# A change to a kernel

A Trainium2 kernel in raw Bass. Each change is traced through the code before it is run; then its result is given, and at the end why.

## The inputs

From the reference program:

~~~python
D_MODEL = 1024
BATCH = 1
SEQ = 256
DEPTH = 2
PLE_DIM = 256
MIX_WIDTH = D_MODEL
RET_HEAD_DIM = 128
RET_HEADS = (MIX_WIDTH // 2) // RET_HEAD_DIM
RET_WIDTH = RET_HEADS * RET_HEAD_DIM
MOBA_HEAD_DIM = 128
MOBA_HEADS = (MIX_WIDTH - RET_WIDTH) // MOBA_HEAD_DIM
MOBA_WIDTH = MOBA_HEADS * MOBA_HEAD_DIM
SPLIT_SIZES = [RET_WIDTH] * 4 + [MOBA_WIDTH] * 4
IN_WIDTH = sum(SPLIT_SIZES)
RET_CHUNK = 128
MOBA_BLOCK = 256
MOBA_TOPK = 3
MOBA_Q_CHUNK = 64
N_BUCKETS = 32
MAX_DISTANCE = 2048
ROPE_THETA = 10000.0
EPS = 1e-6
NEG_INF = -1e30
N_EVEN = (DEPTH + 1) // 2
N_ODD = DEPTH // 2
N_VRES = max(N_EVEN - 1, 0)
MIX_HALF = D_MODEL // 2
RW_WIDTH = MIX_HALF
RW_HEAD_DIM = 64
RW_HEADS = RW_WIDTH // RW_HEAD_DIM
RW_DECAY_RANK = 64
RW_ICLR_RANK = 64
RW_GATE_RANK = 128
RW_VRES_RANK = 32
RW_SHIFT_COLS = 3 * RW_WIDTH + RW_DECAY_RANK + RW_ICLR_RANK + RW_GATE_RANK
RW_LN_EPS = 64e-5
POOL_WIDTH = MIX_HALF
POOL_WINDOWS = (2, 4, 8, 16)
POOL_GROUPS = len(POOL_WINDOWS)
def setup_inputs(seed=0):
    out = dict(first_inputs(seed))
    for name, value in second_inputs(seed + 1).items():
        if name != "x":
            out[name + "_2"] = value
    return out
def setup_inputs(seed=0):
    import zlib
    import numpy as np
    out = dict(_drawn_inputs(seed))
    spreads = {}
    factors = {'ret_norm_g': 3.928,
     'q_norm_g': 8.0,
     'k_norm_g': 8.0,
     'ple_norm_g': 3.144,
     'norm_mix_g_2': 4.44,
     'norm_ffn_g_2': 4.589,
     'rw_w2_2': 5.876,
     'rw_a0_2': 5.714,
     'rw_k_k_2': 53.288,
     'rw_k_a_2': 4.792,
     'rw_ln_g_2': 59.417,
     'rw_ln_b_2': 8.0,
     'pool_scale_2': 7.602,
     'da_q_norm_2': 44.338,
     'da_k_norm_2': 21.554,
     'da_lam_q1_2': 3.786,
     'da_lam_k1_2': 4.448,
     'da_lam_q2_2': 4.761,
     'da_lam_k2_2': 3.936,
     'da_subln_2': 64.0,
     's5_a_re_2': 64.0,
     's5_a_im_2': 64.0,
     's5_log_step_2': 64.0,
     's5_b_re_2': 64.0,
     's5_b_im_2': 64.0,
     's5_c_re_2': 64.0,
     's5_c_im_2': 64.0,
     'moe_b_group_2': 8.0,
     'moe_b_expert_2': 8.0}
    for name, (base, spread) in spreads.items():
        noise = np.random.default_rng([zlib.crc32(name.encode()), seed]).standard_normal(out[name].shape)
        drawn = base * np.exp(spread * noise) if base else spread * noise
        out[name] = jnp.asarray(drawn.astype(out[name].dtype))
    for name, factor in factors.items():
        out[name] = (out[name] * factor).astype(out[name].dtype)
    return out
~~~

## The kernel

This version passes the check below. Parts that the changes do not touch are left out, as marked.

~~~python
from contextlib import ExitStack
import numpy as np
import concourse.bass as bass
from concourse import mybir
P = 128
S = 256
TT = S // P
D = 1024
KT = D // P
HALF = 512
HT = HALF // P
DEPTH = 2
# ... lines 13 to 25 left out
NE = 32
NG = 4
CAP = 32
HID = 512
SLOTS = 6
# ... lines 31 to 48 left out
def t5_bucket(n):
# ... lines 50 to 52 left out
    return np.where(n < exact, n, np.minimum(large, BUCKETS - 1))
def shape_constants():
# ... lines 55 to 57 left out
    c["ident"] = np.eye(P)
    c["ones"] = np.ones((P, P))
    c["before"] = (p[:, None] < p[None, :]) * 1.0
    c["slots"] = np.tile(np.arange(CAP) + 1, (P, 2))
    c["order"] = np.tile(np.arange(NE) - NE, (P, 1))
    c["full"] = np.tile(CAP * np.arange(1, S // CAP), (P, 1))
# ... lines 64 to 66 left out
    half = 64
    inv = (10000.0 ** (-np.arange(half, dtype=np.float32) / half)).astype(np.float32)
    ang = t.astype(np.float32)[None, :] * np.tile(inv, 2)[:, None]
    first["cos"] = np.cos(ang)
    first["sin"] = np.sin(ang) * np.where(p < half, 1.0, -1.0)[:, None]
    lg = np.log1p(-np.power(2.0, -5.0 - np.arange(RH)))
    dec = np.zeros((P, RH, 3 * P))
    for h in range(RH):
        rel = t[None, :] - p[:, None]
        full = np.where(rel >= 0, np.exp(lg[h] * np.maximum(rel, 0)), 0.0) * P ** -0.5
# ... lines 77 to 105 left out
    causal = np.where(p[None, :] > p[:, None], NEG, 0.0)
# ... lines 107 to 111 left out
def packed(consts):
    where, at = {}, 0
    for k, v in consts.items():
        where[k] = (at, v.shape[1])
        at += v.shape[1]
    return np.ascontiguousarray(np.concatenate(list(consts.values()), axis=1)), where
# ... lines 118 to 141 left out
class Program:
    def __init__(self, nc, A, out, wheres, ctx):
# ... lines 144 to 146 left out
        self.ring = sb("weight_ring", [P, SLOTS, SW])
# ... lines 148 to 156 left out
        self.small = sb("small", [P, 512])
        self.banks = ctx.enter_context(nc.psum_tensor("banks", [P, 8 * 512], F32))
        self.ps = [self.banks[:, b * 512:(b + 1) * 512] for b in range(8)]
        self.landed = [nc.alloc_semaphore(f"weights_landed_{s}") for s in range(SLOTS)]
# ... lines 161 to 170 left out
        self.moe_landed = [[[nc.alloc_semaphore(f"moe{ly}_{pair}_landed_{j}") for j in range(SLOTS)]
# ... lines 172 to 197 left out
    def send(self, sp, upto):
        while self.sent < min(upto, self.limit):
            i = self.sent
            src, k, n = self.chunks[i]
            if i - SLOTS in self.free_when:
                sp.wait_ge(*self.free_when[i - SLOTS])
            at = self.slot(i)
            sp.dma_start(self.ring[:, at, 0:k * n], src).then_inc(self.landed[at], 16)
            self.sent += 1
    def slot(self, i):
        return (i + (TURNED if i >= self.turned_from else 0)) % SLOTS
    def chunk(self, pe, i):
        at = self.slot(i)
        pe.wait_ge(self.landed[at], 16 * sum(self.slot(j) == at for j in range(i + 1)))
# ... lines 212 to 215 left out
def stage_norm(g, name, gain, s_gain=None):
# ... lines 217 to 219 left out
    sm = g.small
    ident = g.con("ident")
    def act(eng):
        for tt in range(TT):
# ... lines 224 to 233 left out
        for tt in range(TT):
# ... lines 235 to 245 left out
    def pe(eng):
        eng.wait_ge(s_xs, TT)
        for b in range(4):
            for kk in range(2):
                for tt in range(TT):
                    k = 2 * b + kk
                    ins = eng.transpose(g.ps[b][:, kk * S + tt * P:kk * S + tt * P + P],
                                        g.xs[:, tt, k * P:(k + 1) * P], ident)
# ... lines 254 to 261 left out
        ins = pe.matmul(bank, lhsT[:, k, tt * P:(tt + 1) * P], w[:, k, n], start=(k == 0), stop=(k == k_all - 1))
# ... lines 263 to 268 left out
class TileNorm:
    def __init__(self, g, sems, k, at, gain, banks):
        self.g, self.gain, self.banks = g, gain, banks
        sm = g.small
# ... lines 273 to 277 left out
    def squares(self, act, tt, ch):
        half = slice(ch * HALF, (ch + 1) * HALF)
        j = 2 * tt + ch
        act.activation(self.g.xs[:, tt, half], self.g.x[:, tt, half], ACT.Square,
# ... lines 282 to 296 left out
    def transposes(self, pe, tt):
        pe.wait_ge(*self.s_xs(tt + 1))
        for b in range(2):
            if tt:
                pe.wait_ge(*self.s_hT(b + 1))
            for kk in range(4):
                k = 4 * b + kk
                ins = pe.transpose(self.g.ps[self.banks[b]][:, kk * P:(kk + 1) * P],
                                   self.g.xs[:, tt, k * P:(k + 1) * P], self.g.con("ident"))
# ... lines 306 to 336 left out
def first_layers(g):
    nc, A, ps = g.nc, g.A, g.ps
    ident = g.con("ident")
# ... lines 340 to 364 left out
    sm = g.small
# ... lines 366 to 392 left out
    UNITS = ((4, 0), (5, 0), (4, 1), (5, 1), (0, 0), (0, 1), (1, 0), (1, 1), (2, 0), (2, 1), (6, 0), (6, 1),
# ... lines 394 to 398 left out
    part = lambda j: (slice(None), j // 2, slice((j % 2) * HALF, (j % 2 + 1) * HALF))
    with nc.Block() as block:
        @block.sync
        def _(sp):
# ... lines 403 to 414 left out
            g.send(sp, SLOTS)
# ... lines 416 to 428 left out
            g.send(sp, SLOTS + 3)
            sp.wait_ge(*layer[0].pt2(1))
            sp.dma_start(ptok, A["p"][1, 0].rearrange("(a p) n -> p a n", p=P)).then_inc(s_tok[1], 16)
            g.send(sp, per * DEPTH + SLOTS)
        @block.scalar
        def _(act):
            def copy_out(q, u):
                ch, half = UNITS[u]
                bank = ps[UNIT_BANK[u]]
                act.wait_ge(*q.prj(u + 1))
                if ch == 2:
                    ins = act.copy(rv[:, half, :], bank)
                elif ch == 6:
                    ins = act.copy(mv[:, half, :], bank)
                elif ch == 3:
                    ins = act.activation(g.mixn[:, half, 0:HALF], bank, ACT.Silu)
                elif ch == 7:
                    ins = act.activation(g.mixn[:, half, HALF:D], bank, ACT.Silu)
                else:
                    ins = act.copy(mqk[:, half, (ch - 4) * HALF:(ch - 3) * HALF], bank)
# ... lines 449 to 477 left out
            for l in range(DEPTH):
# ... lines 479 to 503 left out
                for h in range(RH):
                    act.wait_ge(*q.mb(h + 1))
                    for tt in range(TT):
                        seg = slice(0, P) if tt == 0 else slice(P, 3 * P)
# ... lines 508 to 551 left out
        def _(dve):
# ... lines 553 to 564 left out
            def rotated(q, b):
# ... lines 566 to 569 left out
                lo, hi = slice(0, 64), slice(64, P)
# ... lines 571 to 687 left out
        def _(pe):
            def project(l, u):
                q = layer[l]
                ch, half = UNITS[u]
                bank = ps[UNIT_BANK[u]]
                w = g.chunk(pe, per * l + UNIT_CHUNK[u])
                if ch < 2:
                    for hh in range(2):
                        h = 2 * half + hh
# ... lines 697 to 699 left out
                else:
                    for k in range(KT):
                        ins = pe.matmul(bank, g.hT[:, k, half * P:(half + 1) * P], w[:, k, :],
                                        start=(k == 0), stop=(k == KT - 1))
                ins.then_inc(q.prj.sem, 1)
            def mix_transposes(q, tt):
                pe.wait_ge(*q.mix(tt + 1))
                for b in range(2):
                    for kk in range(4):
                        k = 4 * b + kk
                        ins = pe.transpose(ps[2 + b][:, kk * P:(kk + 1) * P], g.mixn[:, tt, k * P:(k + 1) * P], ident)
                    ins.then_inc(q.mt.sem, 1)
            def natural(l, chunk, lhsT, j, bank, sem):
                tt, ch = divmod(j, 2)
                project_natural(g, pe, per * l + chunk, lhsT, ps[bank], tt, slice(0, 512)).then_inc(sem, 1)
            def e_in(l, j):
                tt, ch = divmod(j, 2)
                project_natural(g, pe, per * l + 10, pT, ps[6 + ch], tt, slice(ch * HALF, (ch + 1) * HALF)).then_inc(layer[l].e.sem, 1)
            pe.wait_ge(s_res, 16)
            n_in[0].transposes(pe, 0)
            for l in range(DEPTH):
# ... lines 721 to 742 left out
                for kk in range(2):
                    for tt in range(TT):
                        ins = pe.transpose(ps[0][:, kk * S + tt * P:kk * S + tt * P + P], ptok[:, tt, kk * P:(kk + 1) * P], ident)
# ... lines 746 to 753 left out
                for b in range(4):
                    for hh in range(2):
                        for tt in range(TT):
                            j = 2 * b + hh
                            ins = pe.transpose(ps[b][:, hh * S + tt * P:hh * S + tt * P + P], mqk[:, tt, j * P:(j + 1) * P], ident)
# ... lines 759 to 774 left out
                for h in range(RH):
                    pe.wait_ge(*q.sT(h + 1))
                    hs = slice(h * P, (h + 1) * P)
# ... lines 778 to 787 left out
                for h in range(RH):
                    pe.wait_ge(*q.p(2 * h + 2))
                    for j in range(3):
                        ins = pe.transpose(ps[h][:, j * P:(j + 1) * P], pb[h][:, j * P:(j + 1) * P], ident)
# ... lines 792 to 795 left out
                for h in range(RH):
                    pe.wait_ge(*q.pT(h + 1))
                    hs = slice(h * P, (h + 1) * P)
# ... lines 799 to 836 left out
def even_layer(g, c0):
    nc, A, ps = g.nc, g.A, g.ps
    g.at = 0
    ident = g.con("ident")
# ... lines 841 to 869 left out
    sm = g.small
# ... lines 871 to 879 left out
    T, Z = blocks(hT_flat[:, 0:1024]), blocks(hT_flat[:, 1024:2048])
# ... lines 881 to 886 left out
    half = lambda ap, q: ap[:, q].rearrange("p a i t -> p (a i) t")
# ... lines 888 to 917 left out
    with nc.Block() as block:
# ... lines 919 to 955 left out
        def _(act):
# ... lines 957 to 1010 left out
            for q in range(2):
                act.wait_ge(s_T0, q + 1)
                act.copy(half(T, q), of_bank(2 + q)).then_inc(s_T0c, 1)
# ... lines 1014 to 1024 left out
            for lev in range(1, 6):
                for q in range(2):
                    act.wait_ge(s_Z, 2 * (lev - 1) + q + 1)
                    act.copy(half(Z, q), of_bank(q)).then_inc(s_Zc, 1)
# ... lines 1029 to 1059 left out
        def _(dve):
# ... lines 1061 to 1117 left out
            for j in range(8):
# ... lines 1119 to 1128 left out
                if j == 1:
                    dve.wait_ge(s_M, 2)
                    dve.wait_ge(s_gc, 2)
                    for p in range(2):
                        link(dve, TT_(half(TTr, p), half(Aab, p), mask8(con["lev0"]), ALU.mult))
                        TT_(half(TTr, p), half(TTr, p), mask8(con["eye"]), ALU.add).then_inc(s_in, 1)
            def masked(lev):
                for q in range(2):
                    if lev > 1:
                        dve.wait_ge(s_Z, 2 * (lev - 2) + q + 1)
                    TT_(half(off, q), half(Aab, q), mask8(con[f"lev{lev}"]), ALU.mult).then_inc(s_off, 1)
# ... lines 1140 to 1151 left out
            for lev in range(1, 6):
                if lev < 5:
                    masked(lev + 1)
                for q in range(2):
                    dve.wait_ge(s_T0c, q + 1)
                    if lev < 5:
                        dve.wait_ge(s_dT, 4 * (lev - 1) + 2 * q + 1)
                        mark(TT_(half(T, q), half(T, q), of_bank(2 + q), ALU.add))
                        dve.wait_ge(s_dT, 4 * (lev - 1) + 2 * q + 2)
                        TT_(half(TTr, q), half(TTr, q), of_bank(4 + q), ALU.add).then_inc(s_up, 1)
                        g.dve_steps.wait(dve)
                        dve.wait_ge(s_up, 2 * (lev - 1) + q + 1)
                    else:
                        dve.wait_ge(s_dT, 16 + q + 1)
                        TT_(half(T, q), half(T, q), of_bank(2 + q), ALU.add).then_inc(s_up, 1)
# ... lines 1167 to 1234 left out
        def _(pe):
            def project(u):
# ... lines 1237 to 1245 left out
                else:
                    ins = project_natural(g, pe, c0 + ch, g.hT, bank, u - 7, slice(0, 512))
# ... lines 1248 to 1283 left out
            for j, (left, right) in enumerate(((a, kk), (k, kk), (a, r), (k, r))):
# ... lines 1285 to 1289 left out
                for tt in range(TT):
                    for i in range(4):
                        for q in range(2):
                            for c2 in range(2):
                                p0, tk = slice(64 * q, 64 * q + 64), slice(tt * P + 64 * c2, tt * P + 64 * c2 + 64)
# ... lines 1295 to 1304 left out
            for tt in range(TT):
                for n in range(4):
                    ins = pe.transpose(ps[2 + tt][:, n * P:(n + 1) * P], v[:, n, tt * P:(tt + 1) * P], ident)
                ins.then_inc(s_vt, 1)
            for b in range(4):
                src, tt = (k, a)[b // 2], b % 2
                pe.wait_ge(s_M, 5 + b)
                for n in range(4):
                    ins = pe.transpose(ps[4 + b][:, n * P:(n + 1) * P], src[:, n, tt * P:(tt + 1) * P], ident)
                ins.then_inc(s_kt, 1)
            rows = [slice(64 * c2, 64 * c2 + 64) for c2 in range(2)]
            each = [(tt, i, c2) for tt in range(TT) for i in range(4) for c2 in range(2)]
            at = lambda tt, i: slice((4 * tt + i) * 64, (4 * tt + i) * 64 + 64)
            pe.wait_ge(s_vc, 2)
            for q in range(2):
                pe.wait_ge(s_in, q + 1)
                for tt, i, c2 in each:
                    ins = pe.matmul(ps[2 + q][rows[c2], at(tt, i)], TTr[rows[c2], q, tt, i, :], ident[rows[c2], rows[c2]],
# ... lines 1323 to 1334 left out
            for out, left in ((4, Aak), (6, Ark)):
                for tt in range(TT):
                    for h in range(8):
                        for c2 in range(2):
                            hs = slice(h * 64, (h + 1) * 64)
# ... lines 1340 to 1351 left out
            for lev in range(1, 6):
                for q in range(2):
# ... lines 1354 to 1358 left out
                    for tt, i, c2 in each:
                        ins = pe.matmul(ps[q][rows[c2], at(tt, i)], off[rows[c2], q, tt, i, :], T[rows[c2], q, tt, i, :],
# ... lines 1361 to 1375 left out
            for q in range(2):
                for tt in range(TT):
                    for i in range(4):
                        for c2 in range(2):
                            ins = pe.matmul(ps[2 * q + tt][rows[c2], i * P:(i + 1) * P], T[rows[c2], q, tt, i, :],
# ... lines 1381 to 1383 left out
            hs = [slice(h * 64, (h + 1) * 64) for h in range(8)]
# ... lines 1385 to 1391 left out
            for c in range(4):
                t, tt = rows[c % 2], c // 2
                tk = slice(c * CH, (c + 1) * CH)
# ... lines 1395 to 1423 left out
            def mix_transposes(tt):
                pe.wait_ge(s_mix, tt + 1)
                pe.wait_ge(s_yr, TT)
                for kt in range(4):
                    ins = pe.transpose(ps[4 + tt][:, kt * P:(kt + 1) * P], g.mixn[:, tt, kt * P:(kt + 1) * P], ident)
# ... lines 1429 to 1459 left out
class S5:
    def __init__(self, g, name):
# ... lines 1462 to 1476 left out
        names = ("t0", "th", "kk", "tmp", "turn", "sn", "cs", "rho", "rho_step", "lr", "li", "fr", "fi", "inv", "sq")
# ... lines 1478 to 1484 left out
        self.lam = g.small[:, 420:428]
        self.half_pi = g.small[:, 428:429]
def s5_parameters(g, s_free):
# ... lines 1488 to 1510 left out
    def constants(act):
# ... lines 1512 to 1517 left out
        act.activation(col["sn"], col["turn"], ACT.Sin, scale=SIN_SCALE).then_inc(s_pw, 1)
        g.act_steps.mark(act.activation(col["cs"], col["turn"], ACT.Abs))
# ... lines 1520 to 1527 left out
    def of_pool(pool):
        link, mark = g.pool_steps.link, g.pool_steps.mark
        TT, TS = pool.tensor_tensor, pool.tensor_scalar
        def turned(re, im, step, t0, th, kk, tmp, turn):
# ... lines 1532 to 1539 left out
            link(pool, TS(turn, th, 1.0 / TWO_PI, None, ALU.mult))
            link(pool, TS(turn, turn, 0.5, None, ALU.min))
            TS(turn, turn, -0.5, None, ALU.max).then_inc(s_th, 1)
# ... lines 1543 to 1546 left out
        turned(v.a_re, v.a_im, v.step, *(col[k] for k in ("t0", "th", "kk", "tmp", "turn")))
# ... lines 1548 to 1553 left out
        link(pool, TT(by_k(v.frac), tm, over(col["turn"]), ALU.mult))
# ... lines 1555 to 1604 left out
def odd_layer(g, c0):
    nc, A, ps, v = g.nc, g.A, g.ps, g.s5
    ident = g.con("ident")
# ... lines 1608 to 1611 left out
    sm = g.small
# ... lines 1613 to 1643 left out
    segs = (slice(0, P), slice(P, W3))
# ... lines 1645 to 1654 left out
    with nc.Block() as block:
# ... lines 1656 to 1876 left out
        def _(pe):
# ... lines 1878 to 1886 left out
            def project(j):
# ... lines 1888 to 1895 left out
                else:
                    ch, tt = (3, j - 6) if j >= 6 else (1 + j % 2, (j - 2) // 2)
                    ins = project_natural(g, pe, c0 + ch, g.hT, bank, tt, slice(0, 512))
# ... lines 1899 to 1901 left out
            for a in range(HT):
                pe.wait_ge(s_ev, a // 2 + 1)
                for r in range(2):
                    for j in range(STEP):
                        for i in range(4):
                            w = slice(32 * i, 32 * i + 32)
# ... lines 1908 to 1917 left out
            for a in range(HT):
                for d in range(STEP):
                    for i in range(4):
                        w = slice(32 * i, 32 * i + 32)
# ... lines 1922 to 1935 left out
            for b in range(4):
                pe.wait_ge(s_ge, b + 1)
                for kk in range(2):
                    for tt in range(TT):
                        j = 2 * b + kk
                        ins = pe.transpose(ps[b][:, kk * S + tt * P:kk * S + tt * P + P], qk[:, tt, j * P:(j + 1) * P], ident)
                ins.then_inc(s_qt, 1)
            def scores(h):
                if h >= 2:
                    pe.wait_ge(s_mk, h - 1)
                for m in range(2):
                    r = slice(DH * m, DH * m + DH)
# ... lines 1948 to 1974 left out
            for h in range(HT):
# ... lines 1976 to 1982 left out
                for j in range(3):
                    ins = pe.transpose(ps[4 + h % 2][:, j * P:(j + 1) * P], attn[h % 2][:, j * P:(j + 1) * P], ident)
# ... lines 1985 to 1988 left out
                hs = slice(h * P, (h + 1) * P)
# ... lines 1990 to 1997 left out
            for tt in range(TT):
                pe.wait_ge(s_on, tt + 1)
                for k in range(4):
                    ins = pe.transpose(ps[4 + tt][:, k * P:(k + 1) * P], g.mixn[:, tt, k * P:(k + 1) * P], ident)
# ... lines 2002 to 2016 left out
class Router:
    def __init__(self, g, ly):
# ... lines 2019 to 2023 left out
        self.sil, self.hid = sil_hid[:, 0:HID], sil_hid[:, HID:]
# ... lines 2025 to 2037 left out
        self.Pm = g.take(TT * 2 * CAP).rearrange("p (a e j) -> p a e j", a=TT, e=2)
        self.w1 = self.Pm.rearrange("p a e j -> p a (e j)")[:, :, 0:NE]
        self.Pg = g.take(TT * 4 * CAP).rearrange("p (a h e j) -> p a h e j", a=TT, h=2, e=2)
        self.PT = g.take(S)
        self.xg = g.take(KT * 2 * CAP).rearrange("p (k j) -> p k j", k=KT)
        self.hidT = g.take(4 * 2 * CAP).rearrange("p (f j) -> p f j", f=4)
# ... lines 2044 to 2046 left out
        sm = g.small
# ... lines 2048 to 2052 left out
        (self.s_sq, self.s_eps, self.s_rt, self.s_xs, self.s_tr, self.s_xT, self.s_wg, self.s_lg, self.s_lo, self.s_gd, self.s_ex,
         self.s_sel, self.s_rk, self.s_turns, self.s_pm, self.s_P, self.s_Pt, self.s_PTc) = sems
# ... lines 2055 to 2060 left out
    def squares(self, act, tt, ch):
        half, j = slice(ch * HALF, (ch + 1) * HALF), 2 * tt + ch
        act.wait_ge(self.s_x, j + 1)
        act.activation(self.g.xs[:, tt, half], self.g.x[:, tt, half], ACT.Square,
# ... lines 2065 to 2074 left out
    def exps(self, act):
        c2 = lambda at: self.g.small[:, at:at + 2]
# ... lines 2077 to 2096 left out
    def select(self, dve):
        g, ps, sm = self.g, self.g.ps, self.g.small
# ... lines 2099 to 2115 left out
        for tt in range(TT):
# ... lines 2117 to 2128 left out
    def shares(self, dve):
        link = self.g.dve_steps.link
        c2 = lambda at: self.g.small[:, at:at + 2]
# ... lines 2132 to 2138 left out
    def largest(self, dve):
        self.g.dve_steps.mark(dve.tensor_reduce(self.g.small[:, 330:331], self.g.ps[4][:, 128:128 + NE], AX.X, ALU.max))
    def count_turns(self, dve):
        g, sm, link = self.g, self.g.small, self.g.dve_steps.link
        more = S // CAP - 1
# ... lines 2144 to 2146 left out
    def gates(self, dve):
        c2 = lambda at: self.g.small[:, at:at + 2]
# ... lines 2149 to 2153 left out
    def keep_clock(self, pe, n):
        ident = self.g.con("ident")
        for _ in range(n):
            pe.matmul(self.g.ps[7][:, 0:P], ident, ident, start=True, stop=True)
    def x_transposes(self, pe, tt, ch):
# ... lines 2159 to 2161 left out
        for kk in range(4):
            k = 4 * ch + kk
            ins = pe.transpose(self.g.ps[6 + ch][:, kk * P:(kk + 1) * P], self.g.x[:, tt, k * P:(k + 1) * P], self.g.con("ident"))
# ... lines 2165 to 2175 left out
        g, ps, sel = self.g, self.g.ps, self.sel
# ... lines 2177 to 2180 left out
        before, ones = g.con("before"), g.con("ones")
# ... lines 2182 to 2190 left out
def expert_functions(g, ly, c0, router):
    nc, A, ps = g.nc, g.A, g.ps
    n_ = f"moe{ly}_"
    ident = g.con("ident")
    gcol, sil, hid, gate, rankm = router.gcol, router.sil, router.hid, router.gate, router.rankm
    Pm, Pg, PT, xg, hidT, y = router.Pm, router.Pg, router.PT, router.xg, router.hidT, router.y
    s_pm, s_P, s_Pt, s_PTc = router.s_pm, router.s_P, router.s_Pt, router.s_PTc
    extra = g.extra
    NP = NE // 2
    ring = moe_ring(g, c0)
    landed = g.moe_landed[ly]
    at_pair = ([[w] for w in ring], extra + [[ring[0]], [ring[1]]], [[ring[(j + 2) % SLOTS]] for j in range(SLOTS)])
    def up_w(where, j, e):
        parts = where[j]
        w = parts[e] if len(parts) == 2 else parts[0][:, e * 2048:(e + 1) * 2048]
        return w.rearrange("p (w k n) -> p w k n", w=2, k=2)
    def down_w(where, j):
        return where[j][0].rearrange("p (e f n) -> p e f n", e=2, f=2)
    s_G, s_xg, s_gu = g.sem(n_ + "gathered"), g.sem(n_ + "x_copied"), g.sem(n_ + "gate_up_quarters")
    s_sl, s_h, s_ht, s_hc = (g.sem(n_ + k) for k in ("silu", "hidden", "hidden_transposed", "hidden_copied"))
    s_da, s_dn, s_yc = (g.sem(n_ + k) for k in ("down_half", "down", "y_copied"))
    s_sub, s_add = g.sem(n_ + "ranks_lowered"), g.sem(n_ + "added")
    s_sum = [g.sem(n_ + f"summed_{b}") for b in range(4)]
    def turns(eng):
        eng.wait_ge(router.s_turns, 1)
        return eng.value_load(g.turns[0:1, 0:1], min_val=1, max_val=S // CAP)
    b_gu, b_dn, b_x, b_t = ps[4], ps[5], ps[6], ps[7]
# ... lines 2218 to 2222 left out
    def sync(sp):
        def released(j, n, more):
            sp.wait_ge(*((s_gu, n * 4 + (more * 4 + j - 3)) if j < 4 else ((s_da, s_dn)[j - 4], n + more)))
        def load(group, pair, j):
            for part, dst in enumerate(at_pair[group][j]):
                n = dst.shape[1]
                sp.dma_start(dst, A["moe_weights"][ly, pair, j][:, part * n:(part + 1) * n]).then_inc(landed[group][j], 16)
# ... lines 2230 to 2232 left out
        for j in range(SLOTS):
            released((2, 3, 4, 5, 4, 5)[j], 0, 1 if j < 4 else 2)
            load(2, 2, j)
        if ly == 0:
            for dst, name in ((g.s5.B[:, 0], "s5_b"), (g.s5.C[0], "s5_c"), (g.s5.bT, "s5_bT")):
                sp.dma_start(dst, A[name]).then_inc(g.s5_bc_landed, 16)
        T = turns(sp)
        with sp.Fori(0, T) as t:
            with sp.Fori(0, NP - 3) as i:
                for j in range(SLOTS):
                    released(j, t * NP + i, 3)
                    load(2, i + 3, j)
            with sp.If(t < T - 1):
                for pair in range(3):
                    for j in range(SLOTS):
                        released(j, t * NP, pair + NP)
                        load(2, pair, j)
        g.limit = len(g.chunks)
        if c0 < g.limit:
            for j in range(SLOTS):
                sp.wait_ge(*((s_gu, T * NP * 4) if j < 4 else ((s_da, s_dn)[j - 4], T * NP)))
                g.send(sp, c0 + j + 1)
        else:
            for j in range(4):
                at = (slice(None), j // 2, slice((j % 2) * 512, (j % 2 + 1) * 512))
                sp.wait_ge(s_add, j + 1)
                sp.dma_start(g.out[0].rearrange("(a p) n -> p a n", p=P)[at], g.x[at]).then_inc(g.out_written, 16)
            sp.wait_ge(g.out_written, 64)
    def scalar(act):
        def of_pair(n):
            act.wait_ge(s_gu, n * 4 + 4)
            act.activation(sil[0:2 * CAP, :], b_gu[0:2 * CAP, :], ACT.Silu).then_inc(s_sl, 1)
            act.wait_ge(s_Pt, n + 1)
            act.copy(PT, b_t[:, S:2 * S]).then_inc(s_PTc, 1)
            act.wait_ge(s_ht, n + 1)
            act.copy(hidT, b_t[:, 0:8 * CAP].rearrange("p (f j) -> p f j", f=4)).then_inc(s_hc, 1)
            act.wait_ge(s_dn, n + 1)
            act.copy(y, b_dn[:, :]).then_inc(s_yc, 1)
        own = 0
        if ly == 0:
            own = 6
            for n in range(own):
                of_pair(n)
                if n == 0:
                    s5_exps(act)
                if n == 3:
                    s5_constants(act)
                if n == 4:
                    s5_tables(act)
        T = turns(act)
        with act.Fori(0, T * NP - own) as i:
            of_pair(i + own)
    def vector(dve):
        slots = g.con("slots").rearrange("p (e j) -> p e j", e=2).unsqueeze(1).to_broadcast([P, TT, 2, CAP])
        of_pair = lambda ap, i: ap[:, :, bass.ds(i * 2, 2)].unsqueeze(3).to_broadcast([P, TT, 2, CAP])
        def pick(i):
            dve.tensor_tensor(Pm, slots, of_pair(rankm, i), ALU.is_equal).then_inc(s_pm, 1)
        def gathered(n):
            for h in range(2):
                dve.wait_ge(s_G, n * 2 + (h + 1))
                k = slice(4 * h, 4 * h + 4)
                dve.tensor_tensor(xg[:, k, :], (b_x, b_dn)[h][:, 0:256].rearrange("p (k j) -> p k j", k=4),
                                  gcol[:, k].unsqueeze(2).to_broadcast([P, 4, 2 * CAP]), ALU.mult).then_inc(s_xg, 1)
        def gated(i, n):
            dve.wait_ge(s_pm, n + 1)
            for h in range(2):
                dve.tensor_tensor(Pg[:, :, h], Pm, of_pair(gate, i), ALU.mult).then_inc(s_P, 1)
            dve.wait_ge(s_P, n * 2 + 2)
        def hidden(n):
            dve.wait_ge(s_sl, n + 1)
            dve.tensor_tensor(hid[0:2 * CAP, :], sil[0:2 * CAP, :], b_gu[2 * CAP:4 * CAP, :], ALU.mult).then_inc(s_h, 1)
        def advance(n, of_next):
            hidden(n)
            gathered(n + 1)
            dve.wait_ge(s_Pt, n + 1)
            gated(of_next, n + 1)
        pick(0)
        router.largest(dve)
        router.shares(dve)
        gathered(0)
        router.gates(dve)
# ... lines 2314 to 2319 stand in the diff
        with dve.Fori(0, T) as t:
            with dve.Fori(0, NP - 2) as i:
                advance(t * NP + i, i + 1)
                pick(i + 2)
            advance(t * NP + (NP - 2), NP - 1)
            dve.tensor_scalar(rankm, rankm, float(-CAP), None, ALU.add).then_inc(s_sub, 1)
            dve.wait_ge(s_sub, t + 1)
            pick(0)
            advance(t * NP + (NP - 1), 0)
            pick(1)
        for j in range(4):
            v = g.x[:, j // 2, (j % 2) * 512:(j % 2 + 1) * 512]
            dve.wait_ge(s_sum[j], T * NP)
            dve.tensor_tensor(v, v, ps[j][:, :], ALU.add).then_inc(s_add, 1)
        dve.wait_ge(s_add, 4)
    def tensor(pe):
        def gather(n):
            pe.wait_ge(s_pm, n + 1)
            for k in range(KT):
                for tt in range(TT):
                    ins = pe.matmul((b_x, b_dn)[k // 4][:, k % 4 * 2 * CAP:(k % 4 + 1) * 2 * CAP], g.xs[:, tt, k * P:(k + 1) * P],
# ... lines 2341 to 2349 stand in the diff
                        q = (2 * which + e) * CAP
                        ins = pe.matmul(b_gu[q:q + CAP, :], xg[:, 2 * quarter + k, e * CAP:(e + 1) * CAP],
# ... lines 2352 to 2359 stand in the diff
                        q = (2 * nh + e) * CAP
                        ins = pe.matmul(b_dn[q:q + CAP, :], hidT[:, 2 * half + f, e * CAP:(e + 1) * CAP],
# ... lines 2362 to 2372 stand in the diff
            ins.then_inc(s_Pt, 1)
            gather(n + 1)
            pe.wait_ge(s_h, n + 1)
            pe.wait_ge(s_PTc, n + 1)
            for f in range(4):
                turn = pe.matmul if f == 0 else pe.transpose
                ins = turn(b_t[:, f * 2 * CAP:(f + 1) * 2 * CAP], hid[0:2 * CAP, f * P:(f + 1) * P],
                           ident[0:2 * CAP, 0:2 * CAP])
# ... lines 2381 to 2400 stand in the diff
def moe_ring(g, c0):
    base = g.slot(c0 - 1) + 1
    return [g.ring[:, (base + j) % SLOTS, :] for j in range(SLOTS)]
def weight_plan(g):
    for i, (name, l, c0, c1, kt) in enumerate(ring_chunks()):
        if name == "odd_w_in" and g.limit == 0:
            g.limit = g.turned_from = i
        g.chunks.append((g.A["ring_weights"][i, :, 0:kt * (c1 - c0)], kt, c1 - c0))
def build(nc, A, out, wheres):
    with ExitStack() as ctx:
        g = Program(nc, A, out, wheres, ctx)
        weight_plan(g)
        c = first_layers(g)
        c = even_layer(g, c)
        odd_layer(g, c)
def laid_out(inputs):
    a = {k: np.asarray(v) for k, v in inputs.items()}
    r = {k: a[k] for k in ("x", "p", "ret_norm_g", "q_norm_g", "k_norm_g", "rel_bias", "ple_norm_g")}
    chunks = ring_chunks()
    r["ring_weights"] = np.zeros((len(chunks), P, SW), np.float32)
    for i, (name, l, n0, n1, kt) in enumerate(chunks):
        w = (a[name] if name in a else a[name + "_2"])[l][:, n0:n1]
        r["ring_weights"][i, :, 0:kt * (n1 - n0)] = w.reshape(kt, P, n1 - n0).transpose(1, 0, 2).reshape(P, -1)
    mw = np.zeros((DEPTH, NE // 2, SLOTS, P, SW), np.float32)
    up = [a[k].reshape(DEPTH, NE // 2, 2, 4, 2, P, HID) for k in ("moe_w_gate_2", "moe_w_up_2")]
    for quarter in range(4):
        for e in range(2):
            for which in range(2):
                at = (2 * e + which) * 1024
                mw[:, :, quarter, :, at:at + 1024] = \
                    up[which][:, :, e, quarter].transpose(0, 1, 3, 2, 4).reshape(DEPTH, NE // 2, P, 1024)
    dn = a["moe_w_down_2"].reshape(DEPTH, NE // 2, 2, 2, 2, P, D)
    for half in range(2):
        mw[:, :, 4 + half] = dn[:, :, :, half].transpose(0, 1, 4, 2, 3, 5).reshape(DEPTH, NE // 2, P, SW)
    r["moe_weights"] = mw
    cols = lambda v: np.ascontiguousarray(v.reshape(v.shape[0], -1, P).transpose(0, 2, 1))
    r["norm_g"] = cols(a["norm_g"])
    r["even_norm_g"] = cols(a["norm_mix_g_2"])[0]
    for k in ("rw_mu", "rw_w0", "rw_a0", "rw_k_k", "rw_k_a", "pool_scale"):
        r[k] = cols(a[k + "_2"])[0]
    r["rw_r_k"] = cols(a["rw_r_k_2"].reshape(1, -1))[0]
    wr = np.concatenate([a["moe_w_group_2"], a["moe_w_expert_2"]], axis=2).reshape(DEPTH, KT, P, 36)
    br = np.concatenate([a["moe_b_group_2"], a["moe_b_expert_2"]], axis=1)
    rows = lambda v: np.broadcast_to(v, (P,) + v.shape[-1:])
    r["moe_par"] = np.concatenate([cols(a["norm_ffn_g_2"]), wr.transpose(0, 2, 1, 3).reshape(DEPTH, P, -1),
                                   np.broadcast_to(br[:, None, :], (DEPTH, P, 36))], axis=2)
    odd = [np.concatenate(list(shape_constants()[3].values()), axis=1)]
    odd += [rows(a[k + "_2"]) for k in ("da_q_norm", "da_k_norm", "da_subln", "da_lam_q1", "da_lam_q2", "da_lam_k1", "da_lam_k2")]
    odd += [cols(a["norm_mix_g_2"])[1], cols(a["s5_d_2"].reshape(1, -1))[0]]
    s5_names = ("s5_a_re", "s5_a_im", "s5_log_step")
    by_tile = lambda v: v.reshape(HT, 4, P)
    odd += [by_tile(a[k + "_2"]).transpose(2, 1, 0).reshape(P, NPAIR) for k in s5_names]
    odd += [np.repeat(by_tile(a[k + "_2"]).transpose(1, 0, 2).reshape(4, HALF), 32, axis=0) for k in s5_names]
    r["odd_par"] = np.concatenate(odd, axis=1)
    b = np.zeros((HT, 4, 2, SC, 2, 2, SP_), np.float32)
    c = np.zeros((2, SP_, 2, 4, HT, 2, SC), np.float32)
    bT = np.zeros((2, SP_, 2, 4, HT, 2, SC), np.float32)
    for ri, (kb, kc) in enumerate((("s5_b_re_2", "s5_c_re_2"), ("s5_b_im_2", "s5_c_im_2"))):
        vb = a[kb][0].reshape(HT, 4, 2, SP_, SC)
        vc = a[kc][0].reshape(HT, 4, 2, SC, SP_)
        for i in range(2):
            b[:, :, i, :, ri, i, :] = vb[:, :, i].transpose(0, 1, 3, 2)
            c[i, :, ri, :, :, i, :] = vc[:, :, i].transpose(3, 1, 0, 2)
            bT[i, :, ri, :, :, i, :] = vb[:, :, i].transpose(2, 1, 0, 3)
    r["s5_b"] = b.transpose(1, 2, 3, 4, 0, 5, 6).reshape(P, 2, HT, P)
    r["s5_c"] = c.reshape(P, 2, NPAIR, 2 * SC)
    r["s5_bT"] = bT.reshape(P, 2, NPAIR, 2 * SC)
    for k in ("rw_w2", "rw_a2", "rw_g2", "rw_ln_g", "rw_ln_b", "pool_w"):
        r[k] = a[k + "_2"]
    return r
def kernel(**inputs):
    import concourse.bacc as _bacc
    from concourse.bass_utils import run_bass_kernel_spmd as _run
    nc = _bacc.Bacc("TRN2", target_bir_lowering=False, num_devices=1)
    arrays = laid_out(inputs)
    wheres = []
    for name, consts in zip(("c_res", "c_first", "c_even", "c_odd"), shape_constants()):
        table, where = packed(consts)
        wheres.append(where)
        if name != "c_odd":
# ... lines 2481 to 2490 left out
~~~

## The check

Each version is built for the chip and then run in the instruction-level simulator with its race detector on. The run must end, and the outputs must be finite and agree with the reference within bounds. A version can fail by a data race, a semaphore race, a deadlock, NaN or inf, wrong values, a read of memory that it has not written, or a refusal by the build. The simulator fills memory that was never written with NaN and refuses most reads of bytes that still belong to an earlier tile.

## Change 1, to the kernel above

~~~diff
--- before.py
+++ after.py
@@ -2314,6 +2314,8 @@
         gated(0, 0)
         pick(1)
         router.count_turns(dve)
+        for j in range(SLOTS):
+            dve.memset(g.small[:, 400 + j:401 + j], 0.0).then_inc(landed[2][j], 32)
         if ly == 0:
             s5_of_vector(dve)
         T = turns(dve)
@@ -2341,9 +2343,14 @@
                                     Pm[:, tt].rearrange("p e j -> p (e j)"), start=(tt == 0), stop=(tt == TT - 1))
                 if k % 4 == 3:
                     ins.then_inc(s_G, 1)
-        def gate_up(quarter, group, m):
+        def arrived(j, group, pairs):
+            if group < 2:
+                pe.wait_ge(landed[group][j], 16 * len(at_pair[group][j]))
+            else:
+                pe.wait_ge(landed[2][j], pairs * 16)
+        def gate_up(quarter, group, pairs):
             where = at_pair[group]
-            pe.wait_ge(landed[group][quarter], 16 * len(where[quarter]) * (m + 1))
+            arrived(quarter, group, pairs)
             for k in range(2):
                 for which in range(2):
                     for e in range(2):
@@ -2352,8 +2359,8 @@
                                         up_w(where, quarter, e)[:, which, k, :], start=(quarter == 0 and k == 0),
                                         stop=(quarter == 3 and k == 1), tile_position=(0, q))
             ins.then_inc(s_gu, 1)
-        def down(half, group, m):
-            pe.wait_ge(landed[group][4 + half], 16 * (m + 1))
+        def down(half, group, pairs):
+            arrived(4 + half, group, pairs)
             for f in range(2):
                 for nh in range(2):
                     for e in range(2):
@@ -2362,11 +2369,11 @@
                                         down_w(at_pair[group], 4 + half)[:, e, f, nh * 512:(nh + 1) * 512],
                                         start=(half == 0 and f == 0), stop=(half == 1 and f == 1), tile_position=(0, q))
             return ins
-        def of_pair(n, group, m, opens=False):
+        def of_pair(n, group, opens=False):
             for quarter in range(4):
                 if quarter % 2 == 0:
                     pe.wait_ge(s_xg, n * 2 + (quarter // 2 + 1))
-                gate_up(quarter, group, m)
+                gate_up(quarter, group, n + 1)
             pe.wait_ge(s_P, n * 2 + 2)
             for tt in range(TT):
                 ins = pe.transpose(b_t[:, S + tt * P:S + (tt + 1) * P], Pg[:, tt].rearrange("p h e j -> p (h e j)"), ident)
@@ -2381,20 +2388,47 @@
             ins.then_inc(s_ht, 1)
             pe.wait_ge(s_xg, n * 2 + 4)
             pe.wait_ge(s_hc, n + 1)
-            down(0, group, m).then_inc(s_da, 1)
-            down(1, group, m).then_inc(s_dn, 1)
+            down(0, group, n + 1).then_inc(s_da, 1)
+            down(1, group, n + 1).then_inc(s_dn, 1)
             pe.wait_ge(s_yc, n + 1)
             for tt in range(TT):
                 for nh in range(2):
                     r = slice(nh * 2 * CAP, (nh + 1) * 2 * CAP)
                     pe.matmul(ps[2 * tt + nh][:, :], PT[r, tt * P:(tt + 1) * P], y[r, :], start=opens, stop=True,
                               skip_group_check=True).then_inc(s_sum[2 * tt + nh], 1)
+        def of_last(pairs):
+            for quarter in range(4):
+                if quarter % 2 == 0:
+                    pe.wait_ge(s_xg, pairs * 2)
+                gate_up(quarter, 2, pairs)
+            pe.wait_ge(s_P, pairs * 2)
+            for tt in range(TT):
+                ins = pe.transpose(b_t[:, S + tt * P:S + (tt + 1) * P], Pg[:, tt].rearrange("p h e j -> p (h e j)"), ident)
+            ins.then_inc(s_Pt, 1)
+            pe.matmul(b_x[:, 0:1], ident, ident[:, 0:1], start=True, stop=True).then_inc(s_G, 2)
+            pe.wait_ge(s_h, pairs)
+            pe.wait_ge(s_PTc, pairs)
+            for f in range(4):
+                turn = pe.matmul if f == 0 else pe.transpose
+                ins = turn(b_t[:, f * 2 * CAP:(f + 1) * 2 * CAP], hid[0:2 * CAP, f * P:(f + 1) * P],
+                           ident[0:2 * CAP, 0:2 * CAP])
+            ins.then_inc(s_ht, 1)
+            pe.wait_ge(s_hc, pairs)
+            down(0, 2, pairs).then_inc(s_da, 1)
+            down(1, 2, pairs).then_inc(s_dn, 1)
+            pe.wait_ge(s_yc, pairs)
+            for tt in range(TT):
+                for nh in range(2):
+                    r = slice(nh * 2 * CAP, (nh + 1) * 2 * CAP)
+                    pe.matmul(ps[2 * tt + nh][:, :], PT[r, tt * P:(tt + 1) * P], y[r, :], start=False, stop=True,
+                              skip_group_check=True).then_inc(s_sum[2 * tt + nh], 1)
         gather(0)
-        of_pair(0, 0, 0, opens=True)
-        of_pair(1, 1, 0)
+        of_pair(0, 0, opens=True)
+        of_pair(1, 1)
         T = turns(pe)
-        with pe.Fori(0, T * NP - 2) as i:
-            of_pair(i + 2, 2, i)
+        with pe.Fori(0, T * NP - 3) as i:
+            of_pair(i + 2, 2)
+        of_last(T * NP)
     return sync, scalar, vector, tensor, gpsimd if ly == 0 else None
 def moe_params(g):
     return g.arena[:, MOE_AT:MOE_AT + KT + KT * 36 + 36]
~~~

### Trace

1. Inventory, in the diff's order.
 - Vector: six memsets of `g.small[:, 400+j]`, each adding 32 to `landed[2][j]`, after `count_turns`.
 - `arrived`: groups 0 and 1 wait for `16 * len(at_pair[group][j])`; group 2 waits for `pairs * 16`.
 - `gate_up`, `down`, `of_pair`: `m` is gone and the pair count `n + 1` is passed.
 - `of_last(pairs)`: a copy of the pair body without `gather(n + 1)`. A one-column matmul into `b_x` (`ps[6]`) adds 2 to `s_G`. It uses banks 4, 5, 6, 7 and 0 to 3.
 - Loop: `T * NP - 3` trips, then `of_last(T * NP)`.

2. Trip counts, with NP = 16. For T = 1, pairs 0 and 1 are peeled, the loop has 13 trips (n = 2 to 14), and `of_last(16)` is n = 15. The total is 16, as before. For T = 2 the loop has 29 trips (n = 2 to 30), and the last is n = 31. Scalar still runs `T * NP` pairs, and vector still runs NP advances per turn. The counts agree.

3. Do the new thresholds on `landed` keep their meaning? Before, n = 2 waited for 16. Now it waits for 48 = 32 from vector + 16 from one load. For n = 10: before 144, now 176 = 32 + 144. For the last pair with T = 1: before 16 * 14 = 224, now 256 = 32 + 224. Groups 0 and 1 use other semaphores; their threshold with m = 0 was `16 * len(...)`, and a down chunk in them has one part (ring slots at j = 4 and 5). The same values result.

4. Can the wait for 48 be met by loads alone, with vector's 32 missing? That needs three loads on slot j. The second load, of pair 3, waits in `released(j, 0, 3)` for `s_gu` at 9 + j when j < 4. For j = 0 that is 9, the first quarter of pair 2, which is itself behind the wait for 48. For j = 4 the wait is `s_da` at 3, also pair 2. So only one load can be outstanding before pair 2, and 48 requires both contributors in full. Later thresholds work the same way: the next load follows consumption of the previous one. No partial sum substitutes.

5. Two producers still share a DMA semaphore. The Trainium skill advises dedicating a semaphore to DMA and having it at 0 at first DMA use. The first group-2 load waits for `s_gu` or `s_da`/`s_dn` values from pair 0 or 1, and for slots 0 and 1 vector's 32 may come before or after it. The multiples of 16 are kept and no wait exists on an intermediate value. This remains a risk about how the check treats mixed incrementers, not a wrong value. The increments of 32 and 2 on compute instructions are likewise unusual; the skill's summary gives 1 for compute, while no printed line shows a refusal.

6. Does vector's 32 depend on tensor work behind pair 2? It follows `gathered(0)`, `gated(0, 0)`, `pick(1)` and `count_turns`. Those need `s_G` from `gather(0)` and router values, not pair 2. Tensor's `turns` already waits for `s_turns`. No cycle.

7. Are columns 400 to 405 of `small` free? Printed users are 330, 420:428 and 428:429. The S5 and Router columns are partly in left-out lines, so ownership of 400 to 405 cannot be shown. The width is 512, so bounds hold.

8. Last pair, T = 1, n = 15, `pairs` = 16. Tensor waits for `s_xg` at 32. Vector's `gathered(15)` brings it to 15 * 2 + 2 = 32. Both waits are met. `s_P` at 32 comes from `gated(0 or NP-1, 15)`, also 2 * 16. `s_Pt` becomes 16, and scalar waits for n + 1 = 16. `s_h` at 16 comes from `hidden(15)`. `s_PTc`, `s_hc` and `s_yc` at 16 match scalar's sixteenth pair.

9. Vector still runs `advance(15, 0)`: `hidden(15)`, then `gathered(16)`, which waits for `s_G` at 33 and 34. Gathers 0 to 15 gave 32, and the dummy adds 2, so 34. No hang. The data are discarded: `gathered(16)` multiplies `b_x[:, 0:256]` and `b_dn[:, 0:256]` into `xg`. Both banks were fully written earlier on those columns, so nothing unwritten is read.

10. Is the dummy write to `b_x` safe? The previous reader of `b_x` is `gathered(15)` h = 0, covered by `pe.wait_ge(s_xg, pairs * 2)`. The next reader waits for `s_G` at 33, raised by this matmul on completion. Operands are 128 x 128 `ident` and a 128 x 1 column, legal. Also `xg` is rewritten by `gathered(16)` only after that increment, and the last gate-up matmuls precede it on tensor, where the skill says matmuls complete in program order. Closed.

11. What guards `b_dn` now? In `of_pair` the lines are `pe.wait_ge(s_xg, n * 2 + 4)`, `pe.wait_ge(s_hc, n + 1)`, then `down(0, ...)`. For n = 15 the first would be 34, meaning `gathered(16)` has finished reading both halves. `of_last` has only `pe.wait_ge(s_hc, pairs)` before `down(0, 2, pairs)`. So the wait for 34 is absent while vector's reader at h = 1, `(b_x, b_dn)[h][:, 0:256]`, still runs.

12. Is there another path from that read to `down`? Vector order: `hidden(15)` raises `s_h` to 16, then `gathered(16)` h = 0, then h = 1 reading `ps[5]`. Tensor: `s_h` at 16, four transposes, `s_ht`; scalar copies `hidT` and raises `s_hc`; tensor waits for 16 and writes `b_dn[q:q + CAP, :]` across 512 columns of all four quadrants. The signal leaves vector at `hidden(15)`, before the reads. Scalar's waits on `s_gu`, `s_Pt`, `s_ht` do not pass through `s_xg`. `s_PTc` stems from tensor and scalar. `arrived(4, 2, 16)` depends on a load released by an earlier pair. None of them comes after `gathered(16)`.

13. So vector's read of bank 5 and tensor's write of the same bank and quadrants are unordered, on the last pair of each expert stage for any T. The skill says a PSUM bank touched by two engines at once is a collision. Values would survive, since the gathered result is unused after the last pair, but the race detector sees the pair.

14. Remaining places. `b_t` is guarded by `s_PTc` and `s_hc`, as before. The final sums wait for `T * NP` on `s_sum`, and 16 increments arrive per bank. `start=False` keeps accumulation. `Pg` is rewritten by `gated(0, 16)` only after `s_Pt` at 16. These close.

15. Weighing: arithmetic and progress hold. The missing order between `gathered(T*NP)` reading `b_dn` and `down` writing it stands on every build, while the shared `landed` semaphore is only a possible objection. The forecast is a data race on PSUM bank 5 in the last pair.

Verdict before the run: it fails with a data race (chance of passing: 7 in 100).

### Result

The version failed with a data race.

~~~text
PsumBankConflict: PSUM bank conflict (core 0): PE WRITE(banks) and the earlier DVE READ(banks) both use PSUM bank 5, partitions 0-31, and nothing orders them: the earlier instruction is DVE instruction #515 and engine PE is only synchronized with DVE instructions through #513.
Prior Instruction I-2948 : DVE TensorTensor wait:S[moe0_gathered]>=R[DVE_tmp_2945] out=[dt.float32@arena_set+4836:[[16960, 128], [1, 256]]] in=[dt.float32@banks_set+2560:[[4096, 128], [1, 256]], dt.float32@arena_set+2784:[[16960, 128], [1, 4], [0, 64]]] op=AluOpType.mult  update:S[moe0_x_copied]++1
Current Instruction I-4616 :  PE Matmult wait:S[moe0_later_landed_4]>=R[PE_tmp_4565] out=[dt.float32@banks_set+2560:[[4096, 32], [1, 512]]] in=[dt.float32@weight_ring_set+12288:[[24576, 128], [1, 512]], dt.float32@arena_set+5092:[[16960, 128], [1, 32]]] start_tensor_calc=True stop_tensor_calc=False tile_size=(128, 32) tile_position=(0, 0) 
~~~

## Trying a fix

Steps 11 to 13 found this: `of_last` dropped the order before `down`. DVE #515 is the h = 1 read of bank 5 (`b_dn`) in `gathered(T * NP)`; PE knows DVE only through #513 when I-4616, `down(0, 2, pairs)`, writes there. The wait for `s_xg` must return.

~~~diff
--- before.py
+++ after.py
@@ -2414,4 +2414,5 @@
                            ident[0:2 * CAP, 0:2 * CAP])
             ins.then_inc(s_ht, 1)
+            pe.wait_ge(s_xg, pairs * 2 + 2)
             pe.wait_ge(s_hc, pairs)
             down(0, 2, pairs).then_inc(s_da, 1)
~~~

With n = pairs - 1, the threshold n * 2 + 4 is pairs * 2 + 2, reached when both halves of `gathered(T * NP)` have read their banks. That work needs only the dummy's 2 on `s_G`, issued earlier, so no cycle arises. What remains is anything hidden later: the mixed increments on `landed` and columns 400 to 405 in the second expert stage, whose other users are partly left out. The run already reached the last pair of the first stage, which lowers that risk. Chance of passing: 88 in 100.

The patched version passed the check.

The pass confirms that the one restored wait cures the fault and leaves no fault that the check reports in either expert stage; the patched version was not run on a chip. It adds no more order than `pe.wait_ge(s_xg, n * 2 + 4)` gave in `of_pair`. It gives up the overlap of the last `down` with vector's discarded `gathered(T * NP)`, and no part of the change.

## Why change 1 failed

The deciding rule is in the Trainium skill's PSUM page: two engines must not touch one bank and quadrant unordered, even when one of them only reads. In `of_pair`, `pe.wait_ge(s_xg, n * 2 + 4)` kept it before the change. On a chip an overlap raises `PSUM_COLLISION`, and the run ends with status 1004, even though no printed line uses this last `xg`.

The trace in hindsight. The forecast was right. Steps 11 and 12 decided it. Step 1 calls `of_last` a copy of the pair body without `gather(n + 1)`; it leaves out that the wait `pe.wait_ge(s_xg, n * 2 + 4)` was dropped too, which step 11 names. Step 12 says "four transposes"; `turn = pe.matmul if f == 0 else pe.transpose` gives one matmul and three transposes. Step 12 also says scalar's waits "do not pass through `s_xg`"; `s_gu` at 64 comes after tensor's wait for `s_xg` at 32, so they do pass through it, but only at 32, which `gathered(15)` raised, and not at 33 or 34. Step 8 says "`gated(0 or NP-1, 15)`"; it is `gated(15, 15)`, from `advance(t * NP + (NP - 2), NP - 1)`. Step 13's "Values would survive" leaves out the collision status the skill gives.

The patched version keeps the memsets adding 32 to `landed[2]` and the increment of 2 on `s_G`, and passes, so step 5's doubt is settled for the check only. Step 7 rested on left-out lines; that pass shows no fault from columns 400 to 405 in the simulator.

To carry over. When a loop body is copied for a peeled last trip and its prefetch is dropped, list every wait of the original and check which ones guarded memory, such as a PSUM bank, that another engine still reads or writes in that trip. Keep each such wait unless another path gives the same order.
